# A change to a kernel

A Trainium2 kernel in raw Bass. Each change is traced through the code before it is run; then its result is given, and at the end why.

## The inputs

From the reference program:

~~~python
D_MODEL = 1024
BATCH = 1
SEQ = 512
DEPTH = 1
MIX_WIDTH = D_MODEL
ATTN_WIDTH = D_MODEL // 2
GDN_WIDTH = MIX_WIDTH - ATTN_WIDTH
DIFF_HEAD_DIM = 128
DIFF_QK_DIM = DIFF_HEAD_DIM // 2
DIFF_HEADS = ATTN_WIDTH // DIFF_HEAD_DIM
ATTN_BLOCK = 128
GDN_HEAD_DIM = 128
GDN_HEADS = GDN_WIDTH // GDN_HEAD_DIM
CONV_WIDTH = 4
GDN_CHUNK = 64
IN_COLS = 3 * ATTN_WIDTH + 4 * GDN_WIDTH + 2 * GDN_HEADS
N_KEYS = 128
N_EXPERTS = N_KEYS * N_KEYS
PEER_HEADS = 8
PEER_TOPK = 16
PEER_KEY_DIM = 256
PEER_HALF = PEER_KEY_DIM // 2
PEER_BLOCK = 128
MOD_CHUNKS = 6
NORM_EPS = 1e-6
NEG_INF = -1e30
kernel_name = "hymba_diffattn_gdn_peer_layer"
_drawn_inputs = setup_inputs
def setup_inputs(seed: int = 0) -> dict:
    key = jax.random.key(seed)
    ks = jax.random.split(key, 24)
    D = D_MODEL
    def nrm(k, shape, scale):
        return jax.random.normal(k, shape, jnp.float32) * scale
    dt = jnp.exp(jax.random.uniform(ks[10], (DEPTH, GDN_HEADS), jnp.float32,
                                    minval=math.log(1e-3), maxval=math.log(1e-1)))
    return {
        "x": nrm(ks[0], (BATCH, SEQ, D), 1.0),
        "c": nrm(ks[1], (BATCH, D), 1.0),
        "w_mod": nrm(ks[2], (DEPTH, D, MOD_CHUNKS * D), 0.5 * D ** -0.5),
        "b_mod": nrm(ks[3], (DEPTH, MOD_CHUNKS * D), 0.01),
        "pre_mix_gain": 1.0 + nrm(ks[4], (DEPTH, D), 0.02),
        "post_mix_gain": 1.0 + nrm(ks[5], (DEPTH, D), 0.02),
        "pre_ffn_gain": 1.0 + nrm(ks[6], (DEPTH, D), 0.02),
        "post_ffn_gain": 1.0 + nrm(ks[7], (DEPTH, D), 0.02),
        "w_in": nrm(ks[8], (DEPTH, D, IN_COLS), D ** -0.5),
        "conv_w": nrm(ks[9], (DEPTH, CONV_WIDTH, 3 * GDN_WIDTH), CONV_WIDTH ** -0.5),
        "a_log": jnp.log(jax.random.uniform(ks[11], (DEPTH, GDN_HEADS), jnp.float32,
                                             minval=1.0, maxval=16.0)),
        "dt_bias": dt + jnp.log(-jnp.expm1(-dt)),
        "lambda_q1": nrm(ks[12], (DEPTH, DIFF_QK_DIM), 0.1),
        "lambda_k1": nrm(ks[13], (DEPTH, DIFF_QK_DIM), 0.1),
        "lambda_q2": nrm(ks[14], (DEPTH, DIFF_QK_DIM), 0.1),
        "lambda_k2": nrm(ks[15], (DEPTH, DIFF_QK_DIM), 0.1),
        "attn_norm_gain": 1.0 + nrm(ks[16], (DEPTH, DIFF_HEAD_DIM), 0.02),
        "gdn_norm_gain": 1.0 + nrm(ks[17], (DEPTH, GDN_HEAD_DIM), 0.02),
        "w_out": nrm(ks[18], (DEPTH, MIX_WIDTH, D), MIX_WIDTH ** -0.5),
        "w_query": nrm(ks[19], (DEPTH, D, PEER_HEADS * PEER_KEY_DIM), D ** -0.5),
        "sub_keys": nrm(ks[20], (DEPTH, PEER_HEADS, 2, N_KEYS, PEER_HALF), PEER_HALF ** -0.5),
        "expert_down": nrm(ks[21], (DEPTH, N_EXPERTS, D), D ** -0.5),
        "expert_up": nrm(ks[22], (DEPTH, N_EXPERTS, D), D ** -0.5),
    }
def setup_inputs(seed=0):
    import zlib
    import numpy as np
    out = dict(_drawn_inputs(seed))
    spreads = {}
    factors = {'post_ffn_gain': 8.0, 'lambda_q2': 4.591, 'gdn_norm_gain': 3.018}
    for name, (base, spread) in spreads.items():
        noise = np.random.default_rng([zlib.crc32(name.encode()), seed]).standard_normal(out[name].shape)
        drawn = base * np.exp(spread * noise) if base else spread * noise
        out[name] = __import__('jax').numpy.asarray(drawn.astype(out[name].dtype))
    for name, factor in factors.items():
        out[name] = (out[name] * factor).astype(out[name].dtype)
    return out
~~~

## The kernel

This version passes the check below. Parts that the changes do not touch are left out, as marked.

~~~python
import math
from contextlib import ExitStack
import concourse.bass as bass
from concourse import mybir
F32 = mybir.dt.float32
F32R = mybir.dt.float32r
BF16 = mybir.dt.bfloat16
I32 = mybir.dt.int32
U32 = mybir.dt.uint32
ALU = mybir.AluOpType
ACT = mybir.ActivationFunctionType
AX_X = mybir.AxisListType.X
P = 128
D = 1024
SEQ = 512
KD = D // P
NB = SEQ // P
H = 4
HD = 128
QK = 64
CH = 64
# ... lines 22 to 24 left out
LOWEST = -3.4e38
LAMBDA_INIT = 0.8 - 0.6 * math.exp(0.0)
PH = 8
TOPK = 16
N_TILES = 128
T_VA, T_Z, T_KQ, T_GDN, T_OUT, T_QUERY = 0, 4, 8, 16, 28, 36
SLOT0 = T_KQ + 2
N_MOD = 48
T_DOWN = 52
T_UP = T_DOWN + N_TILES
# ... lines 35 to 53 stand in the diff
def build(nc, x, c, mod_tiles, mod_bias_col, gain_cols, in_tiles,
          ba_w, conv_col, a_log, dt_bias, lambdas, head_gain_cols, out_tiles, query_tiles, keys_t,
          expert_tiles, out):
    act_dram = nc.dram_tensor("act_scratch", (N_TILES, P, SEQ), F32).ap()
    gate_dram = nc.dram_tensor("gate_scratch", (N_TILES, P, TD), F32).ap()
    x1_dram = nc.dram_tensor("x1_scratch", (NB, P, D), F32).ap()
    with ExitStack() as ctx:
        def sem(name):
            return ctx.enter_context(nc.semaphore(name))
        cursor = [17408]
        def at(name, shape, dt, offset=None):
            size = 2 if dt == BF16 else 4
            for n in shape[1:]:
                size *= n
            offset = cursor[0] if offset is None else offset
            cursor[0] = offset + (size + 31) // 32 * 32
            assert cursor[0] <= 229344, (name, cursor[0])
            return nc.alloc_sbuf_tensor_at(name, shape, dt, offset=offset)
        ident = at("ident", [P, P], F32)
# ... lines 73 to 76 left out
        small = at("small", [P, 64], F32)
        iota16 = at("iota16", [P, TOPK], BF16)
        iotaN = at("iotaN", [P, P], F32)
        gate_m_at = cursor[0]
        gate_m = at("gate_m", [P, D], F32)
        gate_f = at("gate_f", [P, D], F32)
        raw = at("raw", [P, RAW, D], F32)
        whi = at("whi", [P, SPLIT, D], F32R)
        wlo = at("wlo", [P, SPLIT, D], F32R)
# ... lines 86 to 88 left out
        phase = cursor[0]
# ... lines 90 to 98 left out
        kq = cursor[0]
# ... lines 100 to 158 left out
        ROW_BANK = [0, 2, 3, 1]
# ... lines 160 to 166 left out
        alog4 = gsm[:, 208:212]
        dt4 = gsm[:, 212:216]
# ... lines 169 to 183 stand in the diff
        best = at("best", [P, PH, TOPK], F32)
        pos = at("pos", [P, P], U32)
        posi = at("posi", [P, P], U32)
# ... lines 187 to 220 stand in the diff
        s_used = sem("split_used")
        s_x = sem("x_landed")
# ... lines 223 to 261 left out
        s_sc = sem("attn_scores")
# ... lines 263 to 318 left out
        s_qT = sem("query_copied")
        s_qs = sem("key_scores")
        s_S = sem("key_scores_copied")
        s_act = sem("gelu_done")
# ... lines 323 to 337 stand in the diff
        s_chi = sem("coef_hi")
        s_clo = sem("coef_lo")
        s_x1l = sem("x1_landed")
        s_idx = sem("sparse_picks_ready")
# ... lines 342 to 356 left out
        def _(sp):
            dq = sp.dma_start
# ... lines 359 to 373 left out
            def load_raw(n, src):
                if n >= RAW:
                    sp.wait_ge(s_lo, n - RAW + 1)
                dq(raw[:, n % RAW, :], src).then_inc(s_raw[n % RAW], 16)
# ... lines 378 to 381 left out
            for dst, src in [(mrow[:, 0:48], conv_col),
# ... lines 383 to 386 left out
                dq(dst, src).then_inc(s_hc, 16)
            for n in range(4, T_OUT):
# ... lines 389 to 395 stand in the diff
                dq(xn[:, b, :], x[b]).then_inc(s_xr, 16)
            for n in range(4):
                load_raw(T_QUERY + n, query_tiles[n])
            for b in range(NB):
                sp.wait_ge(s_x1[b], 1)
                dq(x1_dram[b], xn[:, b, :]).then_inc(s_x1o, 16)
            sp.wait_ge(s_hlo, 2 * KD)
            sp.wait_ge(s_x1o, 16 * NB)
            dq(keys[:], keys_t).then_inc(s_key, 16)
            for n in range(4, 16):
# ... lines 406 to 412 stand in the diff
                        sp.wait_ge(s_act, t + 1)
                        dq(act_dram[t], aout[:, j % 2, :]).then_inc(s_ast[j % 2], 16)
# ... lines 415 to 457 stand in the diff
            sp.wait_ge(s_out, 16 * NB)
        @block.gpsimd
        def _(pool):
# ... lines 461 to 466 left out
            g.iota(rel[:], pattern=[[-1, 512]], base=384, channel_multiplier=1,
                   allow_small_or_imprecise_dtypes=True)
            g.iota(iota16[:], pattern=[[1, TOPK]], base=0, channel_multiplier=0,
# ... lines 470 to 476 stand in the diff
                            pattern=[[-1, P]], channel_multiplier=1).then_inc(s_pool, 1)
            def lo(n, j):
                pool.wait_ge(s_hi, n + 1)
                g.tensor_tensor(wlo[:, j % SPLIT, :], raw[:, j % RAW, :],
                                whi[:, j % SPLIT, :].bitcast(F32), ALU.subtract).then_inc(s_lo, 1)
            def lows(t0, t1):
# ... lines 483 to 503 stand in the diff
                g.drain()
                g.tensor_tensor(by_head(QKT[:, t, :]), by_head(QKT[:, t, :]), mask4(M_U),
# ... lines 506 to 538 left out
            lows(T_OUT, T_QUERY)
            pool.wait_ge(s_xr, 16 * NB)
# ... lines 541 to 557 stand in the diff
                for k in range(q * APICK, (q + 1) * APICK):
                    g.indirect_dma_start(
                        out=asp[:, k:k + 1], out_offset=None, in_=act_cells,
                        in_offset=bass.IndirectOffsetOnAxis(ap=idx_act[:, k:k + 1], axis=0)
                    ).then_inc(s_asp[q % 2], 16)
            def gather_rows(q):
                for k in range(q * APICK, (q + 1) * APICK):
                    if k >= ROWS:
                        pool.wait_ge(s_axpy, k - ROWS + 1)
                    g.indirect_dma_start(
                        out=rows[:, k % ROWS, :], out_offset=None, in_=expert_rows,
# ... lines 569 to 582 stand in the diff
                g.tensor_tensor(yo[:, b, :], yo[:, b, :], x1[:, b, :], ALU.add).then_inc(s_yo[b], 1)
        @block.scalar
        def _(act):
# ... lines 586 to 591 stand in the diff
            act.wait_ge(s_crow, 16)
            sc.activation(c_row[:], c_row[:], ACT.Silu).then_inc(s_cc, 1)
            act.wait_ge(s_x, 16 * NB)
            for b in range(NB):
                sc.activation(qkvT[:, 0:2, :], xn[:, b, :].rearrange("p (a n) -> p a n", a=2),
                              ACT.Square, accum_out=ssq[:, b:b + 1]).then_inc(s_ssq, 1)
# ... lines 598 to 788 left out
            def x1_square(b):
                act.wait_ge(s_x1[b], 1)
                sc.activation(osq[:, b * D:(b + 1) * D], xn[:, b, :], ACT.Square,
                              accum_out=ssq[:, b:b + 1]).then_inc(s_ssq, 1)
# ... lines 793 to 809 left out
            for n in range(16):
                act.wait_ge(s_used, T_QUERY + n + 1)
                if n >= 2:
# ... lines 813 to 875 stand in the diff
                    last = sc.activation(yo[:, b, w], ysp[:, w] if b == NG else bank[2 * b + half][:],
                                         ACT.Square, accum_out=ssq2[:, 2 * b + half:2 * b + half + 1])
# ... lines 878 to 893 left out
        def _(pe):
# ... lines 895 to 901 stand in the diff
                    w = slice(k * P, (k + 1) * P)
                    mm(out_bank[:], whi[:, slot, w], act_hi[:, k, :], start=(k == 0), stop=False)
                    mm(out_bank[:], whi[:, slot, w], act_lo[:, k, :], start=False, stop=False)
                    last = mm(out_bank[:], wlo[:, slot, w], act_hi[:, k, :], start=False,
                              stop=(k == KD - 1))
                last.then_inc(s_used, 1)
# ... lines 908 to 1217 left out
            for n in range(17):
                if n < 16:
                    split_wait(T_QUERY + n)
                    if n >= 4:
                        pe.wait_ge(s_qT, n - 3)
# ... lines 1223 to 1283 stand in the diff
                for j in range(4):
                    up_tile(i * 4 + j, j, False, False)
# ... lines 1286 to 1288 left out
        def _(dve):
            v = nc.vector
            tt, ts, stt = v.tensor_tensor, v.tensor_scalar, v.scalar_tensor_tensor
# ... lines 1292 to 1647 left out
            for k in range(0, KD, 2):
# ... lines 1649 to 1651 left out
                ts(hfl2[:, (k + 1) % 4, :], bank[4 + (k + 1) % 4][:], acol[:, 1, k + 1:k + 2], bcol[:, 1, k + 1:k + 2],
                   ALU.mult, ALU.add).then_inc(s_hfo, 1)
                low(1, k, hfl2)
                low(1, k + 1, hfl2)
            dve.wait_ge(s_x1o, 16 * NB)
            for n in range(16):
# ... lines 1658 to 1719 stand in the diff
                for m, (op, arg) in enumerate([(ALU.logical_shift_right, 4), (ALU.bitwise_and, 15)]):
                    ts(posi[:], pos[:], arg, None, op)
                    v.drain()
                    v.tensor_copy(posf[:], posi[:])
# ... lines 1724 to 1797 stand in the diff
                    w = slice(k, k + APICK)
                    dve.wait_ge(s_asp[q % 2], 16 * APICK * (q // 2 + 1))
                    tt(csp[:, w], asp[:, w], gsp[:, w], ALU.mult).then_inc(s_csp, 1)
                v.drain()
                dve.wait_ge(s_rowl[k % ROWS // 2], 32 * (k // ROWS + 1))
                c = csp[:, k:k + 1]
                if k == 0:
                    ts(ysp[:], rows[:, 0, :], c, None, ALU.mult).then_inc(s_axpy, 1)
# ... lines 1806 to 1828 stand in the diff
                added += 1
# ... lines 1830 to 1881 left out
    up = a["expert_up"][0].reshape(N_TILES, P, D)
# ... lines 1883 to 1898 left out
        "out_tiles": natural_tiles(a["w_out"][0]),
        "query_tiles": column_tiles(a["w_query"][0]),
        "keys_t": a["sub_keys"][0].reshape(2 * PH, P, P).transpose(2, 0, 1),
        "expert_tiles": np.concatenate([down, up]),
# ... lines 1903 to 1913 left out
~~~

## The check

Each version is built for the chip and then run in the instruction-level simulator with its race detector on. The run must end, and the outputs must be finite and agree with the reference within bounds. A version can fail by a data race, a semaphore race, a deadlock, NaN or inf, wrong values, a read of memory that it has not written, or a refusal by the build. The simulator fills memory that was never written with NaN and refuses most reads of bytes that still belong to an earlier tile.

## Change 1, to the kernel above

~~~diff
--- before.py
+++ after.py
@@ -35,19 +35,18 @@
 T_ALL = T_UP + N_TILES
 RAW = 4
 SPLIT = 2
-AHEAD = RAW + 1
-LEAD, BUILD, REST = 12, 16, (16, 12, 12)
-START = [LEAD + b * BUILD + sum(REST[:b]) for b in range(NB)]
+AHEAD = RAW + 2
+WSLOT = 4
+BEST = [9 + 24 * b for b in range(NB)]
 NG = NB - 1
 TD = NG * P
 ROWS = 8
 PICKS = PH * TOPK
 APICK = 8
-STORE = 8
-RING = 2
+MGROUP = 32
+DOWN_BANK = (6, 7, 4, 5)
+FLIGHT = 32
 FINISH = (3, 0, 1, 2)
-OH = 4
-TOK4 = 4
 def mod_order(m):
     half, r = divmod(m, 24)
     return (3 * half + r % 2, r // 2) if r < 16 else (3 * half + 2, r - 16)
@@ -169,15 +168,17 @@
         bank = [ctx.enter_context(nc.psum_tensor(f"bank{i}", [P, 512], F32)) for i in range(8)]
         cursor[0] = phase
         S = at("S", [P, NB, 2 * PH, P], F32)
-        stage = at("stage", [P, P, P], F32)
-        keys = at("keys", [P, 2 * PH, P], F32, cursor[0] - P * P * 4)
+        keys = at("keys", [P, 2 * PH, P], F32)
         qTs = at("qTs", [P, 2, SEQ], F32)
         hfl2 = at("hfl2", [P, 4, SEQ], F32)
-        cursor[0] = phase + (32 + 64) * 1024
+        zeros = at("zeros", [P, NB * SEQ], F32, kq)
+        cursor[0] = phase + 64 * 1024
+        whi4 = at("whi4", [P, WSLOT, D], F32R)
+        wlo4 = at("wlo4", [P, WSLOT, D], F32R)
+        late = cursor[0]
         aout = at("aout", [P, 2, SEQ], F32)
-        cand_at = cursor[0]
         cand = at("cand", [P, PH, 256], F32)
-        cursor[0] = cand_at + OH * TOK4 * 2 * P * 4
+        match = at("match", [P, PH, TOPK, TOPK], BF16)
         top = at("top", [P, 2 * PH, TOPK], F32)
         topi = at("topi", [P, 2 * PH, TOPK], U32)
         topf = at("topf", [P, 2 * PH, TOPK], BF16)
@@ -187,34 +188,26 @@
         posf = at("posf", [P, P], BF16)
         pick = at("pick", [P, 3, P], F32)
         gsum = at("gsum", [P, 2 * PH], F32)
-        pickT = at("pickT", [P, 4, P], F32)
-        gTh = at("gTh", [P, P], F32R)
-        ohJ = at("ohJ", [P, OH, TOK4 * P], F32R)
-        ohI = at("ohI", [P, OH * TOK4, 2, P], F32R, cand_at)
-        match = at("match", [P, PH, TOPK, TOPK], BF16, cand_at + PH * 256 * 4)
-        def ohE(b, slot):
-            return S[:, b, slot * TOK4:(slot + 1) * TOK4, :]
-        glo = at("glo", [P, RING * TOK4, P], F32, gate_m_at)
+        esp = at("esp", [P, P], F32)
+        idx_cell = at("idx_cell", [P, NG, P], U32)
+        merged = at("merged", [P, NG, P], F32)
         cursor[0] = phase
         a_in = at("a_in", [P, RAW, TD], F32)
         g_in = at("g_in", [P, RAW, TD], F32)
-        cursor[0] = phase + 16 * 1024
-        coef = at("coef", [P, 2, TD], F32)
-        chi = at("chi", [P, 2, TD], F32R)
-        clo = at("clo", [P, 2, TD], F32R)
-        cursor[0] = phase + 28 * 1024
-        x1 = at("x1", [P, NB, D], F32)
-        yo = at("yo", [P, NB, D], F32)
-        ysp = at("ysp", [P, D], F32)
-        rows = at("rows", [P, ROWS, D], F32)
-        picked_at = cursor[0] + 29 * 1024
-        esp = at("esp", [P, P], F32, picked_at)
+        coef = at("coef", [P, WSLOT, TD], F32)
+        chi = at("chi", [P, WSLOT, TD], F32R)
+        clo = at("clo", [P, WSLOT, TD], F32R)
         idx_row = at("idx_row", [P, P], U32)
         idx_act = at("idx_act", [P, P], U32)
         gsp = at("gsp", [P, P], F32)
         asp = at("asp", [P, P], F32)
+        assert cursor[0] <= phase + 32 * 1024
+        rows = at("rows", [P, ROWS, D], F32, phase + 32 * 1024)
+        x1 = at("x1", [P, NB, D], F32, late)
+        yo = at("yo", [P, NB, D], F32)
+        ysp = at("ysp", [P, D], F32)
         csp = at("csp", [P, P], F32)
-        tokcol = small[:, 60:61]
+        tokcol = small[:, 60:64]
         s_raw = [sem(f"raw_landed{i}") for i in range(RAW)]
         s_hi = sem("split_hi_ready")
         s_lo = sem("split_lo_ready")
@@ -323,15 +316,10 @@
         s_ast = [sem(f"act_stored{i}") for i in range(2)]
         s_best = sem("topk_best")
         s_gexp = sem("topk_exp")
-        s_pick = sem("picks_ready")
-        s_pkT = sem("picks_transposed")
-        s_pkc = sem("picks_copied")
-        s_oh = sem("onehots_ready")
-        s_ohl = sem("onehots_low_ready")
-        s_gp = sem("gate_products")
-        s_glo = sem("gate_products_low_copied")
-        s_gev = sem("gates_staged")
-        s_gst = sem("gates_stored")
+        s_zm = sem("zeros_made")
+        s_zst = sem("gate_cells_zeroed")
+        s_mrg = sem("merged_gates_ready")
+        s_sct = [sem(f"gates_scattered{b}") for b in range(NG)]
         s_ain, AIN0 = s_modl[0:4], 16 * 10
         s_gin, GIN0 = s_modl[4:8], 16 * 2
         s_cf = sem("coef_ready")
@@ -389,7 +377,13 @@
                 load_raw(n, in_tiles[n])
                 for m in range(2 * n + 8, min(2 * n + 10, N_MOD)):
                     load_mod(m)
-            for n in range(8):
+            for n in range(4):
+                load_raw(T_OUT + n, out_tiles[n])
+            gate_cells = gate_dram.rearrange("n p t -> (n p t)").rearrange("(p q) -> p q", p=P)
+            sp.wait_ge(s_zm, 1)
+            for q in range(TD * P // (NB * SEQ)):
+                dq(gate_cells[:, q * NB * SEQ:(q + 1) * NB * SEQ], zeros[:]).then_inc(s_zst, 16)
+            for n in range(4, 8):
                 load_raw(T_OUT + n, out_tiles[n])
             sp.wait_ge(s_on, NB)
             for b in range(NB):
@@ -406,7 +400,7 @@
                 load_raw(T_QUERY + n, query_tiles[n])
             for n in range(AHEAD):
                 load_raw(T_DOWN + n, expert_tiles[n])
-            def down_tiles(t0, count, gates_of=None):
+            def down_tiles(t0, count):
                 with sp.Fori(0, count // 4) as i:
                     for j in range(4):
                         t = i * 4 + (t0 + j)
@@ -415,43 +409,38 @@
                         sp.wait_ge(s_lo, t + (T_DOWN + AHEAD - RAW + 1))
                         slot = (T_DOWN + AHEAD + j) % RAW
                         dq(raw[:, slot, :], expert_tiles[t + AHEAD]).then_inc(s_raw[slot], 16)
-                        if gates_of is not None:
-                            e = i * 64 + j * 16
-                            dq(gate_dram[bass.ds(e, 16), :, gates_of * P:(gates_of + 1) * P]
-                               .rearrange("i j t -> j i t"), stage[:, bass.ds(e, 16), :]).then_inc(s_gst, 16)
-            down_tiles(0, LEAD)
+            def gates_in(t, j):
+                dq(a_in[:, j, :], act_dram[t, :, 0:TD]).then_inc(s_ain[j], 16)
+                dq(g_in[:, j, :], gate_dram[t]).then_inc(s_gin[j], 16)
+            down_tiles(0, N_TILES - 4)
+            sp.wait_ge(s_idx, 1)
             for b in range(NG):
-                down_tiles(START[b], BUILD)
-                lead = 0 if b == NG - 1 else REST[b] - STORE
-                if lead:
-                    down_tiles(START[b] + BUILD, lead)
-                sp.wait_ge(s_gev, RING + 32 * (b + 1))
-                down_tiles(START[b] + BUILD + lead, STORE, b)
-            done = START[b] + BUILD + STORE
-            sp.wait_ge(s_gst, 16 * STORE * NG)
+                sp.wait_ge(s_sct[b], 16 * PICKS)
             for r in range(2):
-                sp.wait_ge(s_ast[r], 16 * (done // 2))
+                sp.wait_ge(s_ast[r], 16 * 4)
             for r in range(RAW):
-                dq(a_in[:, r, :], act_dram[r, :, 0:TD]).then_inc(s_ain[r], 16)
-                dq(g_in[:, r, :], gate_dram[r]).then_inc(s_gin[r], 16)
-            down_tiles(done, N_TILES - done)
+                gates_in(r, r)
+            down_tiles(N_TILES - 4, 4)
             for r in range(2):
                 sp.wait_ge(s_ast[r], 16 * (N_TILES // 2))
+            def up_tile(t, j, raw_more, gates_more):
+                slot = (T_UP + AHEAD + j) % RAW
+                if raw_more:
+                    sp.wait_ge(s_lo, t + (T_UP + AHEAD - RAW + 1))
+                    dq(raw[:, slot, :], expert_tiles[t + (N_TILES + AHEAD)]).then_inc(s_raw[slot], 16)
+                if gates_more:
+                    sp.wait_ge(s_cf, t + RAW)
+                    gates_in(t + 2 * RAW - 1, (j + RAW - 1) % RAW)
+            for r in range(RAW - 1):
+                sp.wait_ge(s_cf, r + 1)
+                gates_in(r + RAW, r)
+            with sp.Fori(0, N_TILES // 4 - 2) as i:
+                for j in range(4):
+                    up_tile(i * 4 + j, j, True, True)
             for b in range(NB):
                 dq(x1[:, b, :], x1_dram[b]).then_inc(s_x1l, 16)
-            def up_tile(t, j, more):
-                slot = (T_UP + AHEAD + j) % RAW
-                if more:
-                    sp.wait_ge(s_lo, t + (T_UP + AHEAD - RAW + 1))
-                    dq(raw[:, slot, :], expert_tiles[t + (N_TILES + AHEAD)]).then_inc(s_raw[slot], 16)
-                sp.wait_ge(s_cf, t + 1)
-                dq(a_in[:, j, :], act_dram[t + RAW, :, 0:TD]).then_inc(s_ain[j], 16)
-                dq(g_in[:, j, :], gate_dram[t + RAW]).then_inc(s_gin[j], 16)
-            with sp.Fori(0, N_TILES // 4 - 2) as i:
-                for j in range(4):
-                    up_tile(i * 4 + j, j, True)
-            for t in range(N_TILES - 8, N_TILES - 4):
-                up_tile(t, t % 4, t + AHEAD < N_TILES)
+            for t in range(N_TILES - 8, N_TILES):
+                up_tile(t, t % 4, t + AHEAD < N_TILES, t + 2 * RAW - 1 < N_TILES)
             for b in FINISH:
                 sp.wait_ge(s_yo[b], 1)
                 dq(out[b], yo[:, b, :]).then_inc(s_out, 16)
@@ -470,7 +459,7 @@
                    allow_small_or_imprecise_dtypes=True)
             g.iota(iotaN[:], pattern=[[1, P]], base=0, channel_multiplier=0,
                    allow_small_or_imprecise_dtypes=True)
-            g.iota(tokcol, pattern=[[0, 1]], base=NG * P, channel_multiplier=1,
+            g.iota(tokcol, pattern=[[P, NB]], base=0, channel_multiplier=1,
                    allow_small_or_imprecise_dtypes=True)
             g.drain()
             g.affine_select(out=ident[:], in_=ident[:], compare_op=ALU.not_equal, fill=1.0, base=0,
@@ -483,21 +472,11 @@
                 with pool.Fori(0, (t1 - t0) // RAW) as i:
                     for j in range(RAW):
                         lo(i * RAW + (t0 + j), t0 + j)
-            def lows_and_onehots(t0, b):
-                with pool.Fori(0, BUILD // RAW) as i:
-                    for j in range(RAW):
-                        lo(i * RAW + (t0 + j), t0 + j)
-                        for r in range(2):
-                            slot = 2 * j + r
-                            pool.wait_ge(s_oh, i * 8 + (32 * b + slot + 1))
-                            tok = bass.ds(i * 32 + slot * TOK4, TOK4)
-                            g.tensor_tensor(ohI[:, slot % OH * TOK4:(slot % OH + 1) * TOK4, 1, :],
-                                            ohE(b, slot % OH),
-                                            pickT[:, 3, tok].unsqueeze(2).to_broadcast([P, TOK4, P]),
-                                            ALU.mult).then_inc(s_ohl, 1)
             def by_head(ap):
                 return ap.rearrange("p (h n) -> p h n", h=H)
             lows(0, T_OUT)
+            pool.wait_ge(s_sc, H * NB)
+            g.memset(zeros[:], 0.0).then_inc(s_zm, 1)
             for t in range(0, NB, 2):
                 pool.wait_ge(s_arg, t + 1)
                 g.tensor_tensor(by_head(LM[:, t, :]), by_head(QKT[:, t, :]), mask4(M_INCL), ALU.mult)
@@ -541,17 +520,25 @@
             for b in (0, 2):
                 pool.wait_ge(s_yg, b // 2 + 1)
                 g.tensor_tensor(xn[:, b, :], xn[:, b, :], xs2[:, b, :], ALU.add).then_inc(s_x1[b], 1)
-            first = T_DOWN + LEAD
-            lows(T_QUERY, first)
-            lo(first, first)
-            for b in range(NG):
-                t = T_DOWN + START[b] + 1
-                lows_and_onehots(t, b)
-                lows(t + BUILD, t + BUILD + REST[b])
-            lows(T_DOWN + START[NG] + 1, T_UP + 1)
-            lo(T_UP + 1, T_UP + 1)
+            lows(T_QUERY, T_DOWN)
+            for n in range(T_DOWN, T_DOWN + 2):
+                pool.wait_ge(s_hi, n + 1)
+                g.tensor_tensor(wlo4[:, n % WSLOT, :], raw[:, n % RAW, :],
+                                whi4[:, n % WSLOT, :].bitcast(F32), ALU.subtract).then_inc(s_lo, 1)
             act_cells = act_dram.rearrange("n p s -> (n p s)").unsqueeze(1)
             expert_rows = expert_tiles.rearrange("n p d -> (n p) d")
+            gate_cells = gate_dram.rearrange("n p t -> (n p t)").unsqueeze(1)
+            pool.wait_ge(s_zst, 16 * TD * P // (NB * SEQ))
+            for b in range(NG):
+                for k in range(PICKS):
+                    if k % MGROUP == 0:
+                        pool.wait_ge(s_mrg, (b * PICKS + k) // MGROUP + 1)
+                    if k % 8 == 0 and k >= FLIGHT:
+                        pool.wait_ge(s_sct[b], 16 * (k - FLIGHT + 8))
+                    g.indirect_dma_start(
+                        out=gate_cells,
+                        out_offset=bass.IndirectOffsetOnAxis(ap=idx_cell[:, b, k:k + 1], axis=0),
+                        in_=merged[:, b, k:k + 1], in_offset=None).then_inc(s_sct[b], 16)
             def gather_acts(q):
                 if q >= 2:
                     pool.wait_ge(s_csp, q - 1)
@@ -569,14 +556,13 @@
                         in_offset=bass.IndirectOffsetOnAxis(ap=idx_row[:, k:k + 1], axis=0)
                     ).then_inc(s_rowl[k % ROWS // 2], 16)
             pool.wait_ge(s_idx, 1)
-            pool.wait_ge(s_gst, 16 * STORE * NG)
+            gather_rows(0)
             for r in range(2):
                 pool.wait_ge(s_ast[r], 16 * (N_TILES // 2))
-            for q in range(PICKS // APICK):
+            gather_acts(0)
+            for q in range(1, PICKS // APICK):
                 gather_acts(q)
-                if q >= 1:
-                    gather_rows(q - 1)
-            gather_rows(PICKS // APICK - 1)
+                gather_rows(q)
             pool.wait_ge(s_x1l, 16 * NB)
             for b in (0, 2):
                 pool.wait_ge(s_ygf, b // 2 + 1)
@@ -586,6 +572,9 @@
             sc = nc.scalar
             def hi(n):
                 raw_wait(act, n)
+                if n >= T_DOWN:
+                    sc.copy(whi4[:, n % WSLOT, :], raw[:, n % RAW, :]).then_inc(s_hi, 1)
+                    return
                 if n >= SPLIT:
                     act.wait_ge(s_used, n - SPLIT + 1)
                 sc.copy(whi[:, n % SPLIT, :], raw[:, n % RAW, :]).then_inc(s_hi, 1)
@@ -813,63 +802,53 @@
                     act.wait_ge(s_qs, n - 1)
                 sc.copy(qTs[:, n % 2, :], bank[n % 4][:]).then_inc(s_qT, 1)
                 hi(T_QUERY + n + 2)
-            def down_tiles(t0, count, b=None, first=0):
-                def one(i, j, unguarded=False):
-                    t = i * 4 + (t0 + j)
-                    act.wait_ge(s_used, t + (T_DOWN + 1))
-                    slot = (T_DOWN + 2 + j) % RAW
-                    act.wait_ge(s_raw[slot], i * 16 + 16 * ((T_DOWN + 2 + t0 + j) // RAW + 1))
-                    sc.copy(whi[:, j % SPLIT, :], raw[:, slot, :]).then_inc(s_hi, 1)
-                    if j >= 2 or not unguarded:
-                        act.wait_ge(s_ast[j % 2], i * 32 + 16 * ((t0 + j) // 2))
-                    sc.activation(aout[:, j % 2, :], bank[j][:], ACT.Gelu).then_inc(s_act, 1)
-                    if b is not None:
-                        for r in range(2):
-                            act.wait_ge(s_gp, i * 8 + (32 * b + 2 * j + r + 1))
-                            for u2 in range(2):
-                                k = r * TOK4 + 2 * u2
-                                last = sc.copy(glo[:, k:k + 2, :],
-                                               bank[4 + 2 * r + u2][:].rearrange(
-                                                   "p (t c i) -> p t c i", t=2, c=2)[:, :, 1, :])
-                            last.then_inc(s_glo, 1)
-                if first:
+            def hi_of_down(i, j, t0):
+                n = T_DOWN + 3 + t0 + j
+                act.wait_ge(s_raw[n % RAW], i * 16 + 16 * (n // RAW + 1))
+                sc.copy(whi4[:, n % WSLOT, :], raw[:, n % RAW, :]).then_inc(s_hi, 1)
+            def gelu_of(i, j, t0, guarded=True):
+                act.wait_ge(s_used, i * 4 + (T_DOWN + t0 + j + 1))
+                if guarded:
+                    act.wait_ge(s_ast[j % 2], i * 32 + 16 * ((t0 + j) // 2))
+                sc.activation(aout[:, j % 2, :], bank[DOWN_BANK[j]][:], ACT.Gelu).then_inc(s_act, 1)
+            def down_tiles(t0, count):
+                with act.Fori(0, count // 4) as i:
                     for j in range(4):
-                        one(0, j, True)
-                with act.Fori(first, count // 4) as i:
-                    for j in range(4):
-                        one(i, j)
+                        hi_of_down(i, j, t0)
+                        gelu_of(i, j, t0)
             def picked_exp(b):
                 act.wait_ge(s_best, b + 1)
                 sc.activation(pick[:, 2, :], best[:].rearrange("p h k -> p (h k)"),
                               ACT.Exp).then_inc(s_gexp, 1)
-            down_tiles(0, LEAD - 4, first=1)
-            picked_exp(0)
-            down_tiles(LEAD - 4, 4)
-            for b in range(NG):
-                down_tiles(START[b], BUILD, b)
-                down_tiles(START[b] + BUILD, REST[b] - 4)
-                picked_exp(b + 1)
-                down_tiles(START[b + 1] - 4, 4)
-            down_tiles(START[NG], N_TILES - START[NG])
-            def round_coef(t, j, reused):
+            hi(T_DOWN + 2)
+            for j in range(4):
+                hi_of_down(0, j, 0)
+                gelu_of(0, j, 0, j >= 2)
+            at_tile = 4
+            for b in range(NB):
+                down_tiles(at_tile, BEST[b] - 1 - at_tile)
+                at_tile = BEST[b] - 1
+                picked_exp(b)
+            down_tiles(at_tile, N_TILES - 4 - at_tile)
+            def round_coef(t, j):
                 act.wait_ge(s_cf, t + 1)
-                if reused:
-                    act.wait_ge(s_used, t + (T_UP - 1))
-                sc.copy(chi[:, j % 2, :], coef[:, j % 2, :]).then_inc(s_chi, 1)
-            def hi_ahead(t, j):
-                slot = (T_UP + 2 + j) % RAW
-                act.wait_ge(s_raw[slot], (t - j) * 4 + 16 * ((T_UP + 2 + j) // RAW + 1))
-                act.wait_ge(s_used, t + (T_UP + 1))
-                sc.copy(whi[:, j % SPLIT, :], raw[:, slot, :]).then_inc(s_hi, 1)
-            round_coef(0, 0, False)
-            round_coef(1, 1, False)
+                sc.copy(chi[:, j % WSLOT, :], coef[:, j % WSLOT, :]).then_inc(s_chi, 1)
+            for j in range(4):
+                hi_of_down(0, j, N_TILES - 4)
+                gelu_of(0, j, N_TILES - 4)
+                if j >= 1:
+                    round_coef(j - 1, j - 1)
+            def up_ahead(t, i, j, more):
+                if more:
+                    act.wait_ge(s_used, t + T_UP)
+                    round_coef(t + 3, j + 3)
+                    n = T_UP + 3 + j
+                    act.wait_ge(s_raw[n % RAW], i * 16 + 16 * (n // RAW + 1))
+                    sc.copy(whi4[:, n % WSLOT, :], raw[:, n % RAW, :]).then_inc(s_hi, 1)
             with act.Fori(0, N_TILES // 4 - 1) as i:
                 for j in range(4):
-                    round_coef(i * 4 + (j + 2), j, True)
-                    hi_ahead(i * 4 + j, j)
-            for t in range(N_TILES - 4, N_TILES - 2):
-                round_coef(t + 2, t % 4, True)
-                hi_ahead(t, t % 4)
+                    up_ahead(i * 4 + j, i, j, True)
+            up_ahead(N_TILES - 4, N_TILES // 4 - 1, 0, True)
             def out_square(b):
                 for half in range(2):
                     w = slice(half * 512, (half + 1) * 512)
@@ -895,7 +874,7 @@
             mm = nc.tensor.matmul
             def split_wait(n):
                 pe.wait_ge(s_lo, n + 1)
-            def column_tile(slot, out_bank, h_low=None):
+            def column_tile(slot, out_bank, h_low=None, whi=whi, wlo=wlo):
                 for k in range(KD):
                     if h_low is not None:
                         pe.wait_ge(s_hlo, h_low + k + 1)
@@ -1223,61 +1202,38 @@
                     column_tile(n % SPLIT, bank[n % 4], KD if n == 0 else None)
                 if n >= 1:
                     key_scores(n - 1)
-            pe.wait_ge(s_qT, 16)
-            pe.wait_ge(s_S, 16)
-            def gate_group(q, slot):
-                pe.wait_ge(s_ohl, q + 1)
-                pe.wait_ge(s_gev, q + 1)
-                for tk in range(TOK4):
-                    o = bank[4 + 2 * (slot % 2) + tk // 2][:, (tk % 2) * 2 * P:(tk % 2 + 1) * 2 * P]
-                    last = mm(o, ohJ[:, slot % OH, tk * P:(tk + 1) * P], ohI[:, slot % OH * TOK4 + tk, :, :],
-                              start=True, stop=True)
-                last.then_inc(s_gp, 1)
-            def down_tiles(t0, count, b=None, first=0):
-                def one(i, j, free):
-                    t = i * 4 + (t0 + j)
-                    pe.wait_ge(s_lo, t + (T_DOWN + 1))
-                    if free:
-                        pe.wait_ge(s_act, t - 3)
-                    column_tile(j % SPLIT, bank[j])
-                    if b is not None:
-                        for r in range(2):
-                            gate_group(i * 8 + (32 * b + 2 * j + r), 2 * j + r)
-                if first:
-                    for j in range(4):
-                        one(0, j, False)
-                with pe.Fori(first, count // 4) as i:
-                    for j in range(4):
-                        one(i, j, True)
-            down_tiles(0, LEAD, first=1)
-            for b in range(NG):
-                pe.wait_ge(s_pick, b + 1)
-                pe.wait_ge(s_gev, RING + 32 * b)
-                for v in range(3):
-                    last = nc.tensor.transpose(bank[7][:, v * P:(v + 1) * P], pick[:, v, :], ident[:])
-                last.then_inc(s_pkT, 1)
-                down_tiles(START[b], BUILD, b)
-                down_tiles(START[b] + BUILD, REST[b])
-            down_tiles(START[NG], N_TILES - START[NG])
+            def down_tile(i, j, free):
+                t = i * 4 + j
+                pe.wait_ge(s_lo, t + (T_DOWN + 1))
+                if free:
+                    pe.wait_ge(s_act, t - 3)
+                column_tile(j, bank[DOWN_BANK[j]], None, whi4, wlo4)
+            for j in range(4):
+                if DOWN_BANK[j] == 4:
+                    pe.wait_ge(s_S, 16)
+                down_tile(0, j, False)
+            with pe.Fori(1, N_TILES // 4) as i:
+                for j in range(4):
+                    down_tile(i, j, True)
             def up_tile(t, j, start, stop):
                 pe.wait_ge(s_lo, t + (T_UP + 1))
                 pe.wait_ge(s_clo, t + 1)
                 for b in range(NG):
                     a = blk(b)
+                    if start and b == 2:
+                        pe.wait_ge(s_act, N_TILES)
                     for half in range(2):
                         w = slice(half * 512, (half + 1) * 512)
                         o = bank[2 * b + half][:]
-                        mm(o, chi[:, j % 2, a], whi[:, j % SPLIT, w], start=start, stop=False,
+                        mm(o, chi[:, j % WSLOT, a], whi4[:, j % WSLOT, w], start=start, stop=False,
                            skip_group_check=True)
-                        mm(o, chi[:, j % 2, a], wlo[:, j % SPLIT, w], start=False, stop=False,
+                        mm(o, chi[:, j % WSLOT, a], wlo4[:, j % WSLOT, w], start=False, stop=False,
                            skip_group_check=True)
-                        last = mm(o, clo[:, j % 2, a], whi[:, j % SPLIT, w], start=False, stop=stop,
+                        last = mm(o, clo[:, j % WSLOT, a], whi4[:, j % WSLOT, w], start=False, stop=stop,
                                   skip_group_check=True)
                     if stop and b < NG - 1:
                         last.then_inc(s_yb, 1)
                 last.then_inc(s_used, 1)
-            pe.wait_ge(s_act, N_TILES)
-            pe.wait_ge(s_gev, RING + 32 * NG)
             for t in range(4):
                 up_tile(t, t, t == 0, False)
             with pe.Fori(1, N_TILES // 4 - 1) as i:
@@ -1658,62 +1614,80 @@
                 dve.wait_ge(s_qs, n + 1)
                 v.tensor_copy(S[:, :, n, :], bank[4 + n % 2][:].rearrange("p (b n) -> p b n", b=NB)
                               ).then_inc(s_S, 1)
-            def top16(lists):
-                for vals, _, src in lists:
-                    v.max(vals[:, 0:8], src)
-                v.drain()
-                for vals, idx, src in lists:
-                    v.max_index(idx[:, 0:8], vals[:, 0:8], src)
-                v.drain()
-                for vals, _, src in lists:
-                    v.match_replace(out=src, in_to_replace=vals[:, 0:8], in_values=src, imm_value=LOWEST)
-                v.drain()
-                for vals, _, src in lists:
-                    v.max(vals[:, 8:16], src)
-                v.drain()
-                for vals, idx, src in lists:
-                    v.max_index(idx[:, 8:16], vals[:, 8:16], src)
-            def staged(q0, tok):
-                dve.wait_ge(s_glo, q0 + 2)
-                for s in range(2):
-                    for u2 in range(2):
-                        ps = bank[4 + 2 * s + u2][:].rearrange("p (t c i) -> p t c i", t=2, c=2)
-                        first = tok + (s * TOK4 + u2 * 2)
-                        last = tt(stage[:, :, bass.ds(first, 2)].rearrange("p i t -> p t i"),
-                                  ps[:, :, 0, :],
-                                  glo[:, s * TOK4 + 2 * u2:s * TOK4 + 2 * u2 + 2, :], ALU.add)
-                    last.then_inc(s_gev, 1)
+            split = [T_DOWN + 2]
+            def splits(count):
+                for _ in range(count):
+                    n = split[0]
+                    dve.wait_ge(s_hi, n + 1)
+                    tt(wlo4[:, n % WSLOT, :], raw[:, n % RAW, :], whi4[:, n % WSLOT, :].bitcast(F32),
+                       ALU.subtract).then_inc(s_lo, 1)
+                    split[0] += 1
+            def top16(lists, between):
+                half = len(lists) // 2
+                def maxima(part, w):
+                    for vals, _, src in part:
+                        v.max(vals[:, w], src)
+                def places(part, w):
+                    for vals, idx, src in part:
+                        v.max_index(idx[:, w], vals[:, w], src)
+                def struck(part):
+                    for vals, _, src in part:
+                        v.match_replace(out=src, in_to_replace=vals[:, 0:8], in_values=src,
+                                        imm_value=LOWEST)
+                first, second = slice(0, 8), slice(8, 16)
+                maxima(lists, first)
+                splits(between[0])
+                v.drain()
+                places(lists[:half], first)
+                splits(between[1])
+                places(lists[half:], first)
+                splits(between[2])
+                v.drain()
+                struck(lists[:half])
+                splits(between[3])
+                struck(lists[half:])
+                splits(between[4])
+                v.drain()
+                maxima(lists, second)
+                splits(between[5])
+                v.drain()
+                places(lists[:half], second)
+                splits(between[6])
+                places(lists[half:], second)
+                splits(between[7])
             def sparse_picks():
-                stt(out=esp[:], in0=pick[:, 0, :], scalar=float(P), in1=pick[:, 1, :],
-                    op0=ALU.mult, op1=ALU.add)
-                v.drain()
-                v.tensor_copy(gsp[:], pick[:, 2, :])
                 ts(idx_row[:], esp[:], float(N_TILES * P), None, ALU.add)
-                ts(idx_act[:], esp[:], float(SEQ), tokcol, ALU.mult, ALU.add).then_inc(s_idx, 1)
+                ts(idx_act[:], esp[:], float(SEQ), tokcol[:, NG:NB], ALU.mult, ALU.add)
+                v.tensor_copy(gsp[:], pick[:, 2, :]).then_inc(s_idx, 1)
+            def merge(b):
+                ts(idx_cell[:, b, :], esp[:], float(TD), tokcol[:, b:b + 1], ALU.mult, ALU.add)
+                junk = cand[:].rearrange("p h n -> p (h n)").rearrange("p (k n) -> p k n", n=P)
+                for k in range(PICKS):
+                    if k % 16 == 0:
+                        v.drain()
+                    last = stt(out=junk[:, k % 16, :], in0=esp[:], scalar=esp[:, k:k + 1], in1=pick[:, 2, :],
+                               op0=ALU.is_equal, op1=ALU.mult, accum_out=merged[:, b, k:k + 1])
+                    if k % MGROUP == MGROUP - 1:
+                        last.then_inc(s_mrg, 1)
+                    if k % 16 == 15:
+                        splits(1)
             def retrieve(b):
                 lists = [(top[:, n, :], topi[:, n, :], S[:, b, n, :]) for n in range(2 * PH)]
-                top16(lists[0:1])
-                if b >= 1:
-                    staged(32 * b - 4, 28 * TOK4)
-                top16(lists[1:8])
-                if b >= 1:
-                    staged(32 * b - 2, 30 * TOK4)
-                top16(lists[8:])
+                top16(lists, (1, 1, 0, 1, 0, 1, 1, 0))
                 v.drain()
                 v.tensor_copy(topf[:], topi[:])
                 for h in range(PH):
                     tt(cand[:, h, :].rearrange("p (a c) -> p a c", a=TOPK),
                        top[:, 2 * h, :].unsqueeze(2).to_broadcast([P, TOPK, TOPK]),
                        top[:, 2 * h + 1, :].unsqueeze(1).to_broadcast([P, TOPK, TOPK]), ALU.add)
-                v.drain()
-                if b >= 1:
-                    dve.wait_ge(s_gexp, b)
-                top16([(best[:, h, :], pos[:, h * TOPK:(h + 1) * TOPK], cand[:, h, :]) for h in range(PH)])
+                splits(1)
+                v.drain()
+                top16([(best[:, h, :], pos[:, h * TOPK:(h + 1) * TOPK], cand[:, h, :]) for h in range(PH)],
+                      (0, 0, 1, 0, 0, 0, 1, 0) if b == 0 else (1, 0, 1, 0, 1, 0, 1, 0))
                 v.drain()
                 v.tensor_copy(gsum[:, 0:PH], best[:, :, 0])
-                if b >= 1:
-                    dve.wait_ge(s_pkT, b)
-                v.drain()
+                v.drain()
+                assert split[0] == T_DOWN + BEST[b] + 1, (b, split[0] - T_DOWN)
                 tt(best[:], best[:], gsum[:, 0:PH].unsqueeze(2).to_broadcast([P, PH, TOPK]),
                    ALU.subtract).then_inc(s_best, 1)
                 flat = match[:].rearrange("p h k a -> p (h k) a")
@@ -1724,74 +1698,44 @@
                     v.drain()
                     tt(flat, posf[:].unsqueeze(2).to_broadcast([P, P, TOPK]),
                        iota16[:].unsqueeze(1).to_broadcast([P, P, TOPK]), ALU.is_equal)
+                    splits(1)
                     v.drain()
                     half = topf[:].rearrange("p (h c) k -> p h c k", c=2)[:, :, m, :]
                     tt(match[:], match[:], half.unsqueeze(2).to_broadcast([P, PH, TOPK, TOPK]), ALU.mult)
+                    splits(1)
                     v.drain()
                     v.tensor_reduce(pick[:, m, :], flat, AX_X, ALU.add)
+                v.drain()
+                stt(out=esp[:], in0=pick[:, 0, :], scalar=float(P), in1=pick[:, 1, :],
+                    op0=ALU.mult, op1=ALU.add)
+                splits(1)
                 dve.wait_ge(s_gexp, b + 1)
                 g3 = pick[:, 2, :].rearrange("p (h k) -> p h k", h=PH)
                 v.tensor_reduce(gsum[:, PH:2 * PH], g3, AX_X, ALU.add)
                 v.drain()
                 v.reciprocal(gsum[:, PH:2 * PH], gsum[:, PH:2 * PH])
                 v.drain()
-                last = tt(g3, g3, gsum[:, PH:2 * PH].unsqueeze(2).to_broadcast([P, PH, TOPK]), ALU.mult)
-                if b == NG:
+                tt(g3, g3, gsum[:, PH:2 * PH].unsqueeze(2).to_broadcast([P, PH, TOPK]), ALU.mult)
+                splits(1)
+                v.drain()
+                if b < NG:
+                    merge(b)
+                else:
                     sparse_picks()
-                    return
-                last.then_inc(s_pick, 1)
-                dve.wait_ge(s_pkT, b + 1)
-                v.tensor_copy(pickT[:, 0:2, :], bank[7][:, 0:2 * P].rearrange("p (a n) -> p a n", a=2))
-                v.tensor_copy(gTh[:], bank[7][:, 2 * P:3 * P])
-                v.drain()
-                tt(pickT[:, 3, :], bank[7][:, 2 * P:3 * P], gTh[:].bitcast(F32), ALU.subtract)
-                v.tensor_copy(pickT[:, 2, :], gTh[:].bitcast(F32)).then_inc(s_pkc, 1)
-                v.drain()
-            def onehots(b):
-                def one(i, r, free):
-                    if free:
-                        staged(i * OH + (32 * b + r - OH), i * (OH * TOK4) + (r - OH) * TOK4)
-                    def spread(row, s):
-                        tok = bass.ds(i * (OH * TOK4) + (r + s) * TOK4, TOK4)
-                        return pickT[:, row, tok].unsqueeze(2).to_broadcast([P, TOK4, P])
-                    lane = iotaN[:].unsqueeze(1).to_broadcast([P, TOK4, P])
-                    def by_tok(ap):
-                        return ap.rearrange("p (t n) -> p t n", t=TOK4)
-                    for s in range(2):
-                        tt(ohE(b, r + s), lane, spread(0, s), ALU.is_equal)
-                    for s in range(2):
-                        tt(by_tok(ohJ[:, r + s, :]), lane, spread(1, s), ALU.is_equal)
-                    v.drain()
-                    for s in range(2):
-                        tt(ohI[:, (r + s) * TOK4:(r + s + 1) * TOK4, 0, :], ohE(b, r + s), spread(2, s),
-                           ALU.mult).then_inc(s_oh, 1)
-                v.drain()
-                for r in range(0, OH, 2):
-                    one(0, r, False)
-                if b >= 1:
-                    dve.wait_ge(s_gst, 16 * STORE * b)
-                with dve.Fori(1, 32 // OH) as i:
-                    for r in range(0, OH, 2):
-                        one(i, r, True)
-            dve.sem_inc(s_gev, RING)
+            dve.wait_ge(s_lo, T_DOWN + 2)
             v.drain()
-            for b in range(NG):
+            for b in range(NB):
                 retrieve(b)
-                onehots(b)
-            retrieve(NG)
+            splits(T_UP - split[0])
             def coef_of(t):
                 j = t % RAW
                 dve.wait_ge(s_ain[j], AIN0 + 16 * (t // RAW + 1))
                 dve.wait_ge(s_gin[j], GIN0 + 16 * (t // RAW + 1))
-                tt(coef[:, t % 2, :], a_in[:, j, :], g_in[:, j, :], ALU.mult).then_inc(s_cf, 1)
+                tt(coef[:, t % WSLOT, :], a_in[:, j, :], g_in[:, j, :], ALU.mult).then_inc(s_cf, 1)
             def clo_of(t):
                 dve.wait_ge(s_chi, t + 1)
-                tt(clo[:, t % 2, :], coef[:, t % 2, :], chi[:, t % 2, :].bitcast(F32),
+                tt(clo[:, t % WSLOT, :], coef[:, t % WSLOT, :], chi[:, t % WSLOT, :].bitcast(F32),
                    ALU.subtract).then_inc(s_clo, 1)
-            def lo_of(n):
-                dve.wait_ge(s_hi, n + 1)
-                tt(wlo[:, n % SPLIT, :], raw[:, n % RAW, :], whi[:, n % SPLIT, :].bitcast(F32),
-                   ALU.subtract).then_inc(s_lo, 1)
             def add_row(k):
                 q = k // APICK
                 if k % APICK == 0:
@@ -1806,23 +1750,21 @@
                 else:
                     stt(out=ysp[:], in0=rows[:, k % ROWS, :], scalar=c, in1=ysp[:], op0=ALU.mult,
                         op1=ALU.add).then_inc(s_axpy, 1)
-            for t in range(2):
+            for t in range(4):
                 coef_of(t)
-                v.drain()
+            v.drain()
+            for t in range(3):
+                splits(1)
                 clo_of(t)
-            coef_of(2)
-            dve.wait_ge(s_lo, T_UP + 2)
             added = 0
-            for t in range(N_TILES - 2):
-                clo_of(t + 2)
-                if t == 0:
-                    dve.wait_ge(s_gst, 16 * STORE * NG)
-                while added < min(PICKS, (t - 8) * 11 // 10):
+            for t in range(N_TILES - 3):
+                clo_of(t + 3)
+                while added < min(PICKS, (t - 4) * 11 // 10):
                     add_row(added)
                     added += 1
-                lo_of(T_UP + 2 + t)
-                if t + 3 < N_TILES:
-                    coef_of(t + 3)
+                splits(1)
+                if t + 4 < N_TILES:
+                    coef_of(t + 4)
                 v.drain()
             while added < PICKS:
                 add_row(added)
~~~

### Trace

1. Hunks in order.
- Constants: AHEAD 5 to 6, WSLOT=4, BEST=[9,33,57,81], MGROUP=32, FLIGHT=32, DOWN_BANK=(6,7,4,5).
- SBUF map: `stage` and the one-hot buffers go. `zeros` at `kq`, `whi4`, `wlo4`, `idx_cell`, `merged`, four-slot `coef/chi/clo` come in, and `rows`, `x1`, `yo`, `ysp` move.
- Semaphores: the pick, one-hot and `s_gst` family goes; `s_zm`, `s_zst`, `s_mrg`, `s_sct[b]` come in.
- sync: 24 zero stores to `gate_scratch`, new tile loops, `gates_in`.
- gpsimd: `zeros` memset, 384 indirect scatters, reordered gathers.
- scalar: `hi` into `whi4`, Gelu from `DOWN_BANK`.
- tensor: down and up tiles on four weight slots; gate groups gone.
- vector: `splits`, `merge`, four-deep coefficients.

2. SBUF bytes from `phase`. S is 32 KiB, keys ends at 40, qTs at 44, hfl2 at 52; whi4 is 64-80, wlo4 80-96. From `late` (96 KiB): aout to 100, cand to 108, match to 112, then top through merged, 9536 bytes. Second view: five buffers of 4*384*4 = 6144 bytes give 30720, plus four of 512 = 32768, so the assert holds with equality. rows is 32-64 KiB; x1 96-112, yo 112-128, ysp to 132, csp ends at 135680. In these views the old map ended with ohJ at 118784+5952+2048+512+8192 = 135488. In these views the growth is 192 bytes; `phase` depends on lines left out, so the limit cannot be formed.

3. `zeros` is 8 KiB at `kq`. Pool waits `s_sc >= H*NB`, then memsets and raises `s_zm`; SP waits it. 128*128*384/128 = 49152 elements per partition, in 24 pieces of 2048; the Pool wait `16 * TD * P // (NB * SEQ)` is 384 = 16*24, the full count. What else lies at `kq`, and whether PE can finish the scores before the Pool's LM work, is in left-out lines. The scatters come after the full wait, so the zeroing cannot overwrite a gate.

4. Weight slots. Does `hi` for tile t+3 overwrite whi4 still in use? Slot (t+3)%4 held tile t-1, and ACT passed `s_used >= T_DOWN+t` in the preceding Gelu. The DVE split waits `s_hi`, which carries that to wlo4. Pool raises `s_lo` for T_DOWN and T_DOWN+1; DVE waits `s_lo, T_DOWN + 2` before raising it, so the two incrementers are ordered. raw at t+6 waits `s_lo >= T_DOWN+t+3`, meaning tile t+2, the old owner of that slot, is split. Closed.

5. Split count. Start is T_DOWN+2. Retrieve 0: 5+1+2 = 8, reaching T_DOWN+10 = BEST[0]+1. Afterwards 4+1+1 = 6 plus 8 in merge, then 5+1+4 = 10 in the next retrieve: 24 per block, matching BEST. ACT before `picked_exp(0)` has made hi through T_DOWN+10, so DVE reaches `s_best` without needing more. Later counts 4, 24, 24, 24, 44 are multiples of four. No cycle appears here.

6. PSUM. Down tiles rotate over banks 6,7,4,5; PE waits `s_S, 16` before bank 4 and `s_act, t - 3` on reuse. Up tiles take banks 0-5 and wait `s_act, N_TILES` before b==2 (banks 4,5). Banks 0-3 were read by the query copies; the body of `key_scores`, where `s_qT` may be waited, is left out, but ACT issues its down-tile Gelus after those copies and up tiles follow `s_act`-guarded down tiles. No conflict found.

7. Merge. For pick k, `merged[:, b, k]` sums gates with `esp == esp[k]`, so repeated experts carry equal totals. junk has 16 slots of 128 in cand's 2048 floats, with a drain every 16. `s_mrg` rises at k=31,63,95,127; Pool waits `(b*128+k)//32+1`: 1 at k=0, 7 at b=1,k=64, 12 at b=2,k=96. The cell index is esp*384 + 128b+p, below 2^24, matching the (tile, partition, token) layout. `tokcol` widens to small[:, 60:64]; any other users of 61:63 would be in lines left out.

8. Scatter throttle.
```
if k % 8 == 0 and k >= FLIGHT:
    pool.wait_ge(s_sct[b], 16 * (k - FLIGHT + 8))
```
For b=0, k=0..31 issue 32 DMAs, all on `s_sct[0]`, with no wait on it between them. At k=32 the threshold is 16*8 = 128, while up to 512 increments are in flight. Must these be the increments of DMAs 0..7? The Trainium skill, in "DMA: Bandwidth & Descriptors", says the participating engines finish independently, that two in-flight DMAs sharing a semaphore let a later one's early increments fill the count, and that one semaphore per in-flight slot is needed. So 128 can be made of eight increments from each of sixteen DMAs, or from DMAs 8..15. At k=64 the wait is 640 with 1024 issued; at k=120, 1536 with 1920 issued. Every one of these 12 waits per block can be met by different increments.

9. Does another line fix the order? All these DMAs leave one Pool queue, but the same page does not order completions of DMAs on one queue or across engines. No second semaphore stands beside it. The other printed counts are of another shape: gathers wait `16 * APICK * (q // 2 + 1)` for a full group, rows use `s_rowl[k % ROWS // 2]` with 32 per pair, `s_ast` and `s_raw` have one semaphore per slot, and `s_sct[b] >= 16 * PICKS` on SP is a full count. Only the FLIGHT wait is partial. It protects no buffer, since merged is kept per b, so values do not suffer, but the wait itself is ambiguous.

10. Repeated cells. Two heads may pick one expert for one token, so two scatters write one DRAM cell with nothing ordering them. Among k=0..31 (two heads) about 256 pairs in 16384 cells, over 128 tokens, make a repeat likely. The bytes are equal, so the result is unharmed; it is still an unordered pair of writes, if accesses through an index are tracked by cell.

11. Tail. `gates_in(t+7)` waits `s_cf, t + 4`, so a slot's earlier tile t+3 is consumed. `clo_of(t+3)` waits `s_chi`, raised after `s_used >= T_UP+t`, so tile t-1's clo is free. Splits run T_UP..T_UP+2, then T_UP+3+t to the last tile. `gather_rows(0)` fills eight rows without needing `s_axpy`; `gather_rows(1)` needs axpy 1, fed by `gather_acts(0)`. x1 overlays aout after SP has waited for all `s_ast`. These close.

12. Weighing. The slot, bank and count arithmetic holds. The throttle on `s_sct[b]` is met on every schedule, at the scatter with k=32, and its threshold can be reached by different DMAs' increments. The repeated DRAM cells depend on the picks and on how indexed writes are tracked, so they rank second; the `kq` overlay and 192 bytes are unseen. The forecast is a semaphore race at the partial wait.

Verdict before the run: it fails with a semaphore race (chance of passing: 27 in 100).

### Result

The version failed with a data race.

~~~text
RaceCondition: Single-core race (core 0)
WRITE(gate_scratch) without proper synchronization with prior op WRITE(gate_scratch) that updates gates_scattered0 to 208, but this WRITE only waited on gates_scattered0 >= 0. Both are SDMA packets (numbered per (queue, engine) ring, over the whole run, in the order their producers registered them): prior is packet #12 on SWDGE queue 0 (qPoolDynamic) engine 5; current is packet #22 on SWDGE queue 0 (qPoolDynamic) engine 5: same ring (engine 5), but no packet from #12 up to (not including) #22 carries DMB or WB, and a bit on the later packet itself orders nothing before it. Remedy: DMB or WB on [cut]
Prior Instruction I-858 :  PL DMACopy out=[dt.float32@gate_scratch_set:[[1, 6291456], [1, 1]]] in=[dt.float32@merged_130_set+12:[[384, 128], [1, 1]], dt.uint32@idx_cell_129_set+12:[[384, 128], [1, 1]], R[Pool_last_index_856]] queue=qPoolDynamic mode=Copy oob_is_err=True cce_op=AluOpType.bypass single_packet=False ant_dge_precooked=False  update:S[gates_scattered0]+=16
Current Instruction I-888 :  PL DMACopy out=[dt.float32@gate_scratch_set:[[1, 6291456], [1, 1]]] in=[dt.float32@merged_130_set+22:[[384, 128], [1, 1]], dt.uint32@idx_cell_129_set+22:[[384, 128], [1, 1]], R[Pool_last_index_886]] queue=qPoolDynamic mode=Copy oob_is_err=True cce_op=AluOpType.bypass single_packet=False ant_dge_precooked=False  update:S[gates_scattered0]+=16
~~~

## Trying a fix

Step 10 found it: I-858 and I-888, offsets +12 and +22, are picks 12 and 22, of heads 0 and 1, writing one gate cell; 208 is 16*13, and I-888 waited for nothing. A head's sixteen experts differ, so full-count waits between heads suffice. The remedy is cut.

~~~diff
--- before.py
+++ after.py
@@ -46,5 +46,4 @@
 MGROUP = 32
 DOWN_BANK = (6, 7, 4, 5)
-FLIGHT = 32
 FINISH = (3, 0, 1, 2)
 def mod_order(m):
@@ -534,6 +533,6 @@
                     if k % MGROUP == 0:
                         pool.wait_ge(s_mrg, (b * PICKS + k) // MGROUP + 1)
-                    if k % 8 == 0 and k >= FLIGHT:
-                        pool.wait_ge(s_sct[b], 16 * (k - FLIGHT + 8))
+                    if k % TOPK == 0 and k >= TOPK:
+                        pool.wait_ge(s_sct[b], 16 * k)
                     g.indirect_dma_start(
                         out=gate_cells,
~~~

At each head boundary the Pool waits for 16 * k, every increment issued so far on s_sct[b], so a repeated cell is written only after its earlier write has landed. The ambiguous partial count of step 8 goes too. Blocks write different token columns. No cycle arises, since the wait depends only on scatters already issued. A tie giving one head the same expert twice, or an unseen fault in the later up-tile phase, remains possible. Chance of passing: 77 in 100.

The patched version passed the check.

The run confirms that full-count waits between heads clear the race; the patched version was not run on a chip. The patch cures the fault. Which heads share an expert is known only when the kernel runs, so heads with no shared expert wait too, and no two heads' scatters in a block overlap, where the change kept up to 32 in flight. "Waited for nothing" holds only for `s_sct[0]`; the Pool had waited for `s_mrg`. No run tested the partial wait alone.

## Why change 1 failed

The Trainium skill's "DMA: Bandwidth & Descriptors" decides it: two DMAs through one engine are not ordered, and the completion semaphore is what a kernel can wait on. Before the change, gate products summed repeated picks in PSUM, and dense stores from `stage` wrote each cell once.

By the code, a chip should not be harmed by this pair: equal `esp[k]` makes the `stt` in `merge` sum the same products, so both writes carry the same bytes in either order.

The trace in hindsight. Step 12 ranked the repeated cells second, as dependent on the picks, behind the wait at "the scatter with k=32". Two heads already issue in k=0..31, before any such wait. Step 10's own figures give 256/16384 per token, about two repeats over 128 tokens, so the pair was likely met first. Equal bytes were noted, but a race check judges order, not values.

Step 8 also overreaches in saying the 128 can come "from DMAs 8..15". The same page says an engine's semaphore write lands after that engine's earlier writes, so on each engine the earlier increments come first; a mix of fast and slow engines remains possible. The first run reported nothing at that wait, so whether the checker objects to it is not shown. The patched version has no such partial wait: before each head after the first it waits for `16 * k`, the full count issued in the block.

Step 9 is wrong that "Only the FLIGHT wait is partial". SP's waits for `16 * 4` on `s_ast[r]` are also below the count issued by then. They are safe, because each later store to a slot follows the scalar engine's wait for all earlier stores of that slot, so its increments are ordered after the counted ones.

To carry over. When dense stores become indirect scatters issued as separate DMAs, check whether two of them can name one cell with no wait between them for the earlier one's completion, and count the expected repeats; identical bytes do not order the writes for the race checker.
